# Attention value tiles widened with built-in ones columns, so one matmul gives both the weighted values and the softmax denominators; value bias reloaded per attention layer

A Trainium2 kernel in raw Bass for eight cores, reviewed for correctness before it was run.

## The reference

~~~python
import math
import jax, jax.numpy as jnp
from jax import lax
import numpy as np
D_MODEL = 1024
BATCH = 2
SEQ = 8192
DEPTH = 4
N_MIXERS = 3
N_META = 16
RMS_EPS = 1e-6
N_HEADS = 16
N_KV_HEADS = 4
HEAD_DIM = 64
GROUP = N_HEADS // N_KV_HEADS
WINDOW = 128
BLOCK = 128
N_BUCKETS = 32
MAX_DISTANCE = 128
CONV_WIDTH = 3
POOL_WINDOWS = (2, 4, 8, 16)
N_POOL_GROUPS = len(POOL_WINDOWS)
POOL_GROUP_DIM = D_MODEL // N_POOL_GROUPS
D_FF = ((8 * D_MODEL + 3 * 256 - 1) // (3 * 256)) * 256
N_ATTN = len(range(0, DEPTH, N_MIXERS))
N_CONV = len(range(1, DEPTH, N_MIXERS))
N_POOL = len(range(2, DEPTH, N_MIXERS))
kernel_name = "hybrid_swa_sink_shortconv_pool_decoder"
def rms_norm(x, g):
    xf = x.astype(jnp.float32)
    y = xf * lax.rsqrt(jnp.mean(xf * xf, axis=-1, keepdims=True) + RMS_EPS)
    return (y * g.astype(jnp.float32)).astype(x.dtype)
def rel_bucket(dist):
    max_exact = N_BUCKETS // 2
    d = jnp.maximum(dist, 0)
    df = jnp.maximum(d, 1).astype(jnp.float32)
    large = max_exact + (jnp.log(df / max_exact) / math.log(MAX_DISTANCE / max_exact)
                         * (N_BUCKETS - max_exact)).astype(jnp.int32)
    large = jnp.minimum(large, N_BUCKETS - 1)
    return jnp.where(d < max_exact, d, large)
def rel_bias(rel_table, dist):
    b = rel_table.astype(jnp.float32)[rel_bucket(dist)]
    return jnp.moveaxis(b, -1, 0)
def sliding_window_attention(h, w_qkv, b_qkv, w_o, b_o, sinks, rel_table):
    bsz, L, _ = h.shape
    S = L - N_META
    nb = S // BLOCK
    qkv = h @ w_qkv + b_qkv
    q, k, v = jnp.split(qkv, [N_HEADS * HEAD_DIM, (N_HEADS + N_KV_HEADS) * HEAD_DIM], axis=-1)
    q = q.reshape(bsz, L, N_KV_HEADS, GROUP, HEAD_DIM) * (HEAD_DIM ** -0.5)
    k = k.reshape(bsz, L, N_KV_HEADS, HEAD_DIM)
    v = v.reshape(bsz, L, N_KV_HEADS, HEAD_DIM)
    qm, qr = q[:, :N_META], q[:, N_META:]
    km, kr = k[:, :N_META], k[:, N_META:]
    vm, vr = v[:, :N_META], v[:, N_META:]
    sink = sinks.astype(jnp.float32).reshape(N_KV_HEADS, GROUP)
    im = jnp.arange(N_META)
    dist_mm = im[:, None] - im[None, :]
    s_mm = jnp.einsum('bqkgd,bmkd->bkgqm', qm, km).astype(jnp.float32)
    s_mm = s_mm + rel_bias(rel_table, dist_mm).reshape(N_KV_HEADS, GROUP, N_META, N_META)
    s_mm = jnp.where(dist_mm >= 0, s_mm, -jnp.inf)
    sink_mm = jnp.broadcast_to(sink[None, :, :, None, None], s_mm.shape[:-1] + (1,))
    p_mm = jax.nn.softmax(jnp.concatenate([s_mm, sink_mm], axis=-1), axis=-1)[..., :N_META]
    o_m = jnp.einsum('bkgqm,bmkd->bqkgd', p_mm.astype(v.dtype), vm)
    o_m = o_m.reshape(bsz, N_META, N_HEADS * HEAD_DIM)
    qb = qr.reshape(bsz, nb, BLOCK, N_KV_HEADS, GROUP, HEAD_DIM)
    kb = jnp.pad(kr, ((0, 0), (BLOCK, 0), (0, 0), (0, 0))).reshape(bsz, nb + 1, BLOCK, N_KV_HEADS, HEAD_DIM)
    vb = jnp.pad(vr, ((0, 0), (BLOCK, 0), (0, 0), (0, 0))).reshape(bsz, nb + 1, BLOCK, N_KV_HEADS, HEAD_DIM)
    k_band = jnp.concatenate([kb[:, :-1], kb[:, 1:]], axis=2)
    v_band = jnp.concatenate([vb[:, :-1], vb[:, 1:]], axis=2)
    iq = jnp.arange(BLOCK)[:, None]
    jk = jnp.arange(2 * BLOCK)[None, :]
    dist_band = BLOCK + iq - jk
    blk = jnp.arange(nb)[:, None, None]
    valid = (dist_band >= 0) & (dist_band < WINDOW) & ((blk > 0) | (jk >= BLOCK))
    bias_band = rel_bias(rel_table, dist_band).reshape(N_KV_HEADS, GROUP, BLOCK, 2 * BLOCK)
    qpos = N_META + jnp.arange(nb)[:, None] * BLOCK + jnp.arange(BLOCK)[None, :]
    dist_meta = qpos[:, :, None] - im[None, None, :]
    bias_meta = jnp.moveaxis(rel_bias(rel_table, dist_meta), 0, 1)
    bias_meta = bias_meta.reshape(nb, N_KV_HEADS, GROUP, BLOCK, N_META)
    s_band = jnp.einsum('bnqkgd,bnskd->bnkgqs', qb, k_band).astype(jnp.float32) + bias_band
    s_band = jnp.where(valid[None, :, None, None], s_band, -jnp.inf)
    s_meta = jnp.einsum('bnqkgd,bmkd->bnkgqm', qb, km).astype(jnp.float32) + bias_meta[None]
    sink_b = jnp.broadcast_to(sink[None, None, :, :, None, None], s_band.shape[:-1] + (1,))
    p = jax.nn.softmax(jnp.concatenate([s_meta, s_band, sink_b], axis=-1), axis=-1)
    p_meta = p[..., :N_META].astype(v.dtype)
    p_band = p[..., N_META:N_META + 2 * BLOCK].astype(v.dtype)
    o_r = (jnp.einsum('bnkgqm,bmkd->bnqkgd', p_meta, vm)
           + jnp.einsum('bnkgqs,bnskd->bnqkgd', p_band, v_band))
    o_r = o_r.reshape(bsz, S, N_HEADS * HEAD_DIM)
    o = jnp.concatenate([o_m, o_r], axis=1)
    return o @ w_o + b_o
def short_conv_mixer(h, w_in, conv_w, w_out):
    L = h.shape[1]
    gate_b, gate_c, u = jnp.split(h @ w_in, 3, axis=-1)
    z = gate_c * u
    zp = jnp.pad(z, ((0, 0), (CONV_WIDTH - 1, 0), (0, 0)))
    conv = sum(conv_w[t] * zp[:, t:t + L] for t in range(CONV_WIDTH))
    return (gate_b * conv) @ w_out
def pooling_mixer(h, w_pool, scale):
    bsz, L, D = h.shape
    hf = h.astype(jnp.float32).reshape(bsz, L, N_POOL_GROUPS, POOL_GROUP_DIM)
    cs = jnp.pad(lax.cumsum(hf, axis=1), ((0, 0), (1, 0), (0, 0), (0, 0)))
    t = jnp.arange(L)[:, None]
    win = jnp.array(POOL_WINDOWS, dtype=jnp.int32)[None, :]
    lo = jnp.maximum(t + 1 - win, 0)
    count = jnp.minimum(win, t + 1).astype(jnp.float32)
    lower = cs[:, lo, jnp.arange(N_POOL_GROUPS)[None, :], :]
    mix = (cs[:, 1:] - lower) / count[None, :, :, None] - hf
    out = jnp.einsum('blgc,gcd->blgd', mix.astype(h.dtype), w_pool).reshape(bsz, L, D)
    return out * scale
def swiglu(h, w_gate, w_up, w_down):
    return (jax.nn.silu(h @ w_gate) * (h @ w_up)) @ w_down
def setup_inputs(seed: int = 0) -> dict:
    key = jax.random.key(seed)
    ks = jax.random.split(key, 20)
    f32 = jnp.float32
    qkv_out = (N_HEADS + 2 * N_KV_HEADS) * HEAD_DIM
    nrm = lambda k, shape, s: jax.random.normal(k, shape, f32) * s
    return {
        "x": nrm(ks[0], (BATCH, SEQ, D_MODEL), 1.0),
        "meta_tokens": nrm(ks[1], (N_META, D_MODEL), 1.0),
        "rel_bias_table": nrm(ks[2], (N_BUCKETS, N_HEADS), 0.5),
        "norm_mix": 1.0 + nrm(ks[3], (DEPTH, D_MODEL), 0.02),
        "norm_ffn": 1.0 + nrm(ks[4], (DEPTH, D_MODEL), 0.02),
        "norm_final": 1.0 + nrm(ks[5], (D_MODEL,), 0.02),
        "attn_w_qkv": nrm(ks[6], (N_ATTN, D_MODEL, qkv_out), D_MODEL ** -0.5),
        "attn_b_qkv": nrm(ks[7], (N_ATTN, qkv_out), 0.02),
        "attn_w_o": nrm(ks[8], (N_ATTN, N_HEADS * HEAD_DIM, D_MODEL), (N_HEADS * HEAD_DIM) ** -0.5),
        "attn_b_o": nrm(ks[9], (N_ATTN, D_MODEL), 0.02),
        "attn_sinks": nrm(ks[10], (N_ATTN, N_HEADS), 1.0),
        "conv_w_in": nrm(ks[11], (N_CONV, D_MODEL, 3 * D_MODEL), D_MODEL ** -0.5),
        "conv_w": nrm(ks[12], (N_CONV, CONV_WIDTH, D_MODEL), CONV_WIDTH ** -0.5),
        "conv_w_out": nrm(ks[13], (N_CONV, D_MODEL, D_MODEL), D_MODEL ** -0.5),
        "pool_w": nrm(ks[14], (N_POOL, N_POOL_GROUPS, POOL_GROUP_DIM, POOL_GROUP_DIM), POOL_GROUP_DIM ** -0.5),
        "pool_scale": 1.0 + nrm(ks[15], (N_POOL, D_MODEL), 0.1),
        "ffn_w_gate": nrm(ks[16], (DEPTH, D_MODEL, D_FF), D_MODEL ** -0.5),
        "ffn_w_up": nrm(ks[17], (DEPTH, D_MODEL, D_FF), D_MODEL ** -0.5),
        "ffn_w_down": nrm(ks[18], (DEPTH, D_FF, D_MODEL), D_FF ** -0.5),
    }
def reference(x, meta_tokens, rel_bias_table, norm_mix, norm_ffn, norm_final,
              attn_w_qkv, attn_b_qkv, attn_w_o, attn_b_o, attn_sinks,
              conv_w_in, conv_w, conv_w_out,
              pool_w, pool_scale,
              ffn_w_gate, ffn_w_up, ffn_w_down):
    bsz = x.shape[0]
    meta = jnp.broadcast_to(meta_tokens.astype(x.dtype)[None], (bsz, N_META, D_MODEL))
    h = jnp.concatenate([meta, x], axis=1)
    for i in range(DEPTH):
        kind, j = i % N_MIXERS, i // N_MIXERS
        a = rms_norm(h, norm_mix[i])
        if kind == 0:
            m = sliding_window_attention(a, attn_w_qkv[j], attn_b_qkv[j], attn_w_o[j], attn_b_o[j],
                                         attn_sinks[j], rel_bias_table)
        elif kind == 1:
            m = short_conv_mixer(a, conv_w_in[j], conv_w[j], conv_w_out[j])
        else:
            m = pooling_mixer(a, pool_w[j], pool_scale[j])
        h = h + m.astype(h.dtype)
        h = h + swiglu(rms_norm(h, norm_ffn[i]), ffn_w_gate[i], ffn_w_up[i], ffn_w_down[i])
    h = rms_norm(h, norm_final)
    return h[:, N_META:]
~~~

## The kernel before

This version passed the check below.

Parts that the change does not touch are left out, as marked.

~~~python
import os
import numpy as np
import concourse.bass as bass
import concourse.mybir as mybir
from concourse.bass_utils import run_bass_kernel_spmd
F32 = mybir.dt.float32
BF16 = mybir.dt.bfloat16
AF = mybir.ActivationFunctionType
ALU = mybir.AluOpType
D = 1024
KC = 8
DFF = 2816
FC = 22
NMETA = 16
NHALO = 3
EPS = 1e-6
N_CORES = 8
SEQ = 8192
CHUNK = 2048
POOL_W = (2, 2, 4, 4, 8, 8, 16, 16)
SLOT_ORDER = (0, 2, 1, 3)
RING_ELEMS = 2048
NSLOT = 6
# ... lines 24 to 28 left out
_I = _Rec()
# ... lines 30 to 34 left out
class Prog:
    ENGS = ("pe", "act", "dve", "pool", "sp")
# ... lines 37 to 41 left out
    def buf(self, *key):
# ... lines 43 to 45 left out
        return b
    def op(self, eng, fn, reads=(), writes=(), inc=True, dma=None):
        raw = {}
        war = {}
# ... lines 50 to 96 left out
    def emit(self, nc, final_waits):
        sems = {}
        for k in list(self.cnt.keys()):
            sems[k] = nc.alloc_semaphore("s_" + str(k).replace(" ", "").replace("'", "").replace("(", "").replace(")", "").replace(",", "_"))
        qmap = {"pe": "tensor", "act": "scalar", "dve": "vector", "pool": "gpsimd", "sp": "sync"}
        with nc.Block() as block:
            for eng in self.ENGS:
                lst = self.q[eng]
                fw = final_waits if eng == "sp" else ()
                def body(e, lst=lst, fw=fw):
                    for waits, fn, incinfo in lst:
# ... lines 108 to 116 left out
def _arr(W):
    K, M = W.shape
# ... lines 119 to 132 left out
HCOLS = NMETA + 144 + CHUNK
LEFT = 144
XT = LEFT + 144 + CHUNK
NLAYER = 4
NPASS = 3
PASS = (
# ... lines 139 to 142 left out
NT = 768
TMAX = 416
LAST_TILES0 = ((160, 256), (416, 256))
OUT_TILES = tuple(n for _, n in LAST_TILES0) + tuple(n for p in PASS[1:] for _, n in p["tiles"])
NVS = 7
HTILES = tuple((p["c0"] + a, n, KC * (p["c0"] + a)) for p in PASS for a, n in p["tiles"])
# ... lines 149 to 152 left out
KTC = 64 + NVS * 192
SINK_ROW = 32
MASKED = -30000.0
# ... lines 156 to 161 left out
def _run(main, side=(), share=1.0):
# ... lines 163 to 166 left out
    for cost, step in main:
        step()
        done += cost
        while i < n and (i + 1) * total <= done * n * 1.0001:
            side[i]()
            i += 1
# ... lines 173 to 175 left out
def build():
    nc = bass.Bass("TRN2", target_bir_lowering=False)
    P = Prog()
    B = P.buf
    def din(name, shape):
        return nc.dram_tensor(name, list(shape), F32, kind="ExternalInput").ap()
# ... lines 182 to 190 left out
    ab_d = din("attn_b", [2, 128, 18])
    abv_d = din("attn_bv", [2, 128, 256])
    sink_d = din("attn_sink", [2, 16])
    eb_d = din("bias_band", [128, 2 * 4 * 512])
# ... lines 195 to 202 left out
    out_d = nc.dram_tensor("out", [128, KC * CHUNK], F32, kind="ExternalOutput").ap()
    def sb(name, shape, dt=F32):
        return nc.alloc_sbuf_tensor("sb_" + name, list(shape), dt)
    h_raw = sb("h", [128, KC * HCOLS])
    abm_raw = sb("abm", [128, KC * NT], BF16)
    abm = abm_raw[:].rearrange("p (k t) -> p k t", k=KC)
    abf = sb("abf", [128, KC, NT], BF16)
    qt_raw = sb("qt", [128, KC * NT], BF16)
    qt = qt_raw[:].rearrange("p (k t) -> p k t", k=KC)
    gbf_raw = sb("gbf", [128, 8 * NT], BF16)
    gbf = gbf_raw[:].rearrange("p (k t) -> p k t", k=8)
    abl = qt_raw[:, KC * 288:KC * 448].rearrange("p (k t) -> p k t", k=KC)
    kt = sb("kt", [128, 2, KTC], BF16)
    va = sb("va", [128, NVS, 256], BF16)
    vbe = sb("vbe", [128, NVS, 256], BF16)
    vbo = sb("vbo", [128, NVS, 256], BF16)
    vm = sb("vm", [NMETA, 256], BF16)
    ring = sb("ring", [128, NSLOT, RING_ELEMS], BF16)
    onesb = sb("onesb", [128, 128], BF16)
    ones64 = sb("ones64", [128, 64], BF16)
    flags = sb("flags", [128, 2])
    gam = sb("gam", [128, 9 * KC])
    epsb = sb("epsb", [128, 1])
    eb = sb("eb", [128, 2 * 4 * 512])
    ebm = qt_raw[0:64, KC * 448:KC * 448 + 512].bitcast(F32)
    attb = sb("attb", [128, 2, 18])
    attbv = sb("attbv", [128, 2, 256])
    sinkst = sb("sinkst", [128, 2 * 16])
    cw = sb("cw", [128, 3 * KC])
    psc = sb("psc", [128, KC])
    pic = sb("pic", [128, KC * NMETA])
    NSQ = 4
    LAG = 3
    sq = sb("sq", [128, NSQ, TMAX], BF16)
    sqf = sb("sqf", [128, 3, TMAX])
    rstd = sb("rstd", [128, 2, TMAX])
    sgt = sb("sgt", [128, 2, TMAX])
    rden = sb("rden", [128, 2, 256])
    scr = sb("scr", [128, 1312])
    ebf = scr[:, 0:1024]
# ... lines 243 to 247 left out
    NPT = 4
    Pt = sb("Pt", [128, NPT, 512], BF16)
    zcar = sb("zcar", [128, KC, 2])
    acar = sb("acar", [128, KC, NMETA])
    tmpb = rden[:, 0, 0:KC * NMETA].rearrange("p (k t) -> p k t", k=KC)
    ps = [nc.alloc_psum_tensor("ps%d" % i, [128, 512], F32) for i in range(8)]
    psb = [B("ps", i) for i in range(8)]
# ... lines 255 to 257 left out
    def hk(k, c0, c1):
        return [B("h", k, i) for i in _keys(c0, c1)]
    def tk(name, k, c0, c1):
        return [B(name, k, i) for i in _keys(c0, c1)]
    def tall(name, c0=0, c1=NT):
# ... lines 263 to 266 left out
    def claim(region, bufs):
        P.alias(owner.get(region, []), bufs)
        owner[region] = list(bufs)
    rot = {}
    def nxt(name, pool=(0, 1)):
        i = rot.get(name, 0)
        rot[name] = i + 1
        return pool[i % len(pool)]
    def sload(dst, src, sem, *keys):
        bs = [B(*k) for k in keys]
        P.op("sp", _I.dma_start(out=dst, in_=src), writes=bs, dma=sem)
        return bs
    claim("scr", [B("ebf")])
    hall = lambda c0, c1: [("h", k, i) for k in range(KC) for i in _keys(c0, c1)]
    def x_load(i, sem, k0=0, k1=KC, reads=()):
        c0, n, o = HTILES[i]
        d = o + (KC * LEFT if i else 0)
        P.op("sp", _I.dma_start(out=h_raw[:, o + k0 * n:o + k1 * n], in_=x_d[:, d + k0 * n:d + k1 * n]), reads=reads,
             writes=[B("h", k, j) for k in range(k0, k1) for j in _keys(c0, c0 + n)], dma=sem)
    for a in range(0, KC, 2):
        x_load(0, ("x0", a), a, a + 2)
        if a == 0:
            sload(gam[:], gam_d, "s0", ("gam",))
    small = []
    small += sload(attb[:], ab_d.rearrange("l p c -> p l c"), "s1", ("attb",))
    small += sload(attbv[:], abv_d.rearrange("l p c -> p l c"), "s1", ("attbv",))
    for r in (SINK_ROW, 64 + SINK_ROW):
        small += sload(sinkst[r:r + 1, :], sink_d.rearrange("l c -> (l c)").unsqueeze(0), "s1", ("sinkst", r))
    small += sload(flags[:], flag_d, "s1", ("flags",))
    small += sload(ebm, ebm_d, "s1", ("ebm",))
    for b in small:
        b.lw = ("s1", P.cnt["s1"])
    o = KC * HTILES[0][1]
    sload(xl, x_d[:, o:o + KC * LEFT].rearrange("p (k t) -> p k t", k=KC), "x1", ("xl",))
    x_load(1, "x2")
    sload(ebf, ebf_d, "s2", ("ebf",))
    sload(eb[:], eb_d, "s3", ("eb",))
    small = []
    small += sload(cw[:], cw_d, "s4", ("cw",))
    small += sload(psc[:], psc_d, "s4", ("psc",))
    small += sload(pic[:], pic_d, "s4", ("pic",))
    for b in small:
        b.lw = ("s4", P.cnt["s4"])
    for i in (2, 3):
        x_load(i, ("x", i))
    def load_rest():
        for i in (4, 5):
            x_load(i, ("x", i), reads=tk("gbf", 7, 0, 32))
    P.op("dve", _I.memset(onesb[:], 1.0 / 1024.0), writes=[B("onesb")])
    P.op("dve", _I.memset(ones64[:], 1.0), writes=[B("ones64")])
    P.op("dve", _I.memset(epsb[:], EPS), writes=[B("epsb")])
    P.op("dve", _I.memset(kt[:], 0.0), writes=[b for pr in range(2) for b in ktk(pr, 0, KTC)])
    P.op("dve", _I.memset(va[:, 0, :], 0.0), writes=[B("va", 0)])
    P.op("dve", _I.memset(vbe[:], 0.0), writes=[B("vbe", s) for s in range(NVS)])
    P.op("dve", _I.memset(vbo[:], 0.0), writes=[B("vbo", s) for s in range(NVS)])
    P.op("dve", _I.memset(zcar[:], 0.0), writes=[B("zcar", c) for c in range(KC)])
    P.op("dve", _I.memset(acar[:], 0.0), writes=[B("acar", c) for c in range(KC)])
    unit_ctr = [0]
    def load_unit(src_ap, nelem):
        s = unit_ctr[0] % NSLOT
        after = [B("h", KC - 1, 0)] if unit_ctr[0] == 1 else []
        unit_ctr[0] += 1
        P.op("pool", _I.dma_start(out=ring[:, s, 0:nelem], in_=src_ap), reads=after, writes=[B("ring", s)], dma=("ring", s))
        return s
    ctr = {"sq": 0, "sqf": 0, "nrm": 0}
    def norm_steps(hsrc, hkeys, n, g, dst, dkeys, quads=True):
        st = {}
        def setup():
            st["ri"] = ctr["nrm"] % 2
            st["bank"] = n_banks[0][st["ri"]]
            ctr["nrm"] += 1
            st["sq"] = {}
        def total(si, first, last):
            bank = st["bank"]
            P.op("pe", _I.matmul(ps[bank][:, 0:n], lhsT=onesb[:], rhs=sq[:, si, 0:n], start=first, stop=last),
                 reads=[B("sq", si), B("onesb")], writes=[psb[bank]], inc=True)
        def square(k):
            if k == 0:
                setup()
            if k < KC:
                si = ctr["sq"] % NSQ
                ctr["sq"] += 1
                st["sq"][k] = si
                P.op("act", _I.activation(out=sq[:, si, 0:n], in_=hsrc(k), func=AF.Square),
                     reads=hkeys(k), writes=[B("sq", si)])
            j = k - LAG
            if j >= 0:
                total(st["sq"][j], j == 0, j == KC - 1)
        def square4(k):
# ... lines 356 to 358 left out
            if k < KC:
                f = ctr["sqf"] % 3
                ctr["sqf"] += 1
                st["f"][k] = f
                P.op("act", _I.activation(out=sqf[:, f, 0:n], in_=hsrc(k), func=AF.Square),
                     reads=hkeys(k), writes=[B("sqf", f)])
            j = k - 1
            if 0 <= j < KC and j % 4:
                f = st["f"][j]
                acc = st["f"][j - 1] if j % 4 == 1 else st["acc"]
# ... lines 369 to 373 left out
                else:
                    out, key = sqf[:, f, 0:n], B("sqf", f)
                    st["acc"] = f
                P.op("dve", _I.tensor_tensor(out=out, in0=sqf[:, acc, 0:n], in1=sqf[:, f, 0:n], op=ALU.add),
                     reads=[B("sqf", acc), B("sqf", f)], writes=[key])
            if k in (6, 10):
# ... lines 380 to 423 left out
    def out_tiles(l, p):
        return LAST_TILES0 if (l == NLAYER - 1 and p == 0) else PASS[p]["tiles"]
    def norm_ffn(l, p, quads=True):
        steps = []
        for t in out_tiles(l, p):
# ... lines 429 to 431 left out
        return steps
    def h_add(p, t, m, bank, scalar_ap=None, mult=False, rd=()):
        c0 = PASS[p]["c0"] + t[0]
        n = t[1]
# ... lines 436 to 447 left out
    main_banks = [MAIN6]
    def group(bank, n, s, off, src, sname, t, nk=KC, rows=128):
        for k in range(nk):
            P.op("pe", _I.matmul(ps[bank][:, 0:n], lhsT=ring[:, s, off + k * 128:off + k * 128 + 128],
                                 rhs=src[:, k, t[0]:t[0] + t[1]], start=(k == 0), stop=(k == nk - 1)),
                 reads=[B("ring", s)] + tk(sname, k, t[0], t[0] + t[1]), writes=[psb[bank]], inc=(k == nk - 1))
    FGRP = ((0, 8), (8, 7), (15, 7))
# ... lines 455 to 493 left out
    def proj_out(l, p, kind, j):
        steps = []
        tiles = out_tiles(l, p)
        if kind == 2:
            slot = {}
            def pstep(m, t):
# ... lines 500 to 504 left out
                for cc in range(2):
                    off = cc * 256 + (m % 2) * 128
                    P.op("pe", _I.matmul(ps[bank][:, 0:t[1]], lhsT=ring[:, s, off:off + 128],
                                         rhs=qt[:, gq * 2 + cc, t[0]:t[0] + t[1]], start=(cc == 0), stop=(cc == 1)),
                         reads=[B("ring", s)] + tk("qt", gq * 2 + cc, t[0], t[0] + t[1]), writes=[psb[bank]], inc=(cc == 1))
                h_add(p, t, m, bank, scalar_ap=psc[:, m:m + 1], mult=True, rd=[B("psc")])
            for m in range(KC):
                for t in tiles:
# ... lines 513 to 528 left out
        return steps
    def bcast_last(ap, n):
        return bass.AP(ap.tensor, ap.offset, [list(d) for d in ap.ap] + [[0, n]])
    def kcol(p, pos):
        b = pos // 128
        return 192 * (b - PASS[p]["b0"]) + 64 + pos - 128 * b
    def vslot(p, b):
        return b - PASS[p]["b0"]
    def attn_in(l, j, p):
        steps = []
        tiles = PASS[p]["tiles"]
        abx, abn = in_of(l, p)
        qx, qn = q_of(l, p)
        def tables():
            if p == 0:
                if l > 0:
                    claim("scr", [B("ebf")])
                    P.op("sp", _I.dma_start(out=ebf, in_=ebf_d), writes=[B("ebf")], dma=("ebf", l))
                else:
                    P.op("act", _I.activation(out=eb[:], in_=eb[:], func=AF.Exp), reads=[B("eb")], writes=[B("eb")])
                    P.op("act", _I.activation(out=ebm, in_=ebm, func=AF.Exp), reads=[B("ebm")], writes=[B("ebm")])
                P.op("act", _I.activation(out=ebf, in_=ebf, func=AF.Exp), reads=[B("ebf")], writes=[B("ebf")])
                for par, r in ((0, SINK_ROW), (1, 64 + SINK_ROW)):
                    srow = sinkst[r:r + 1, j * 16:(j + 1) * 16]
                    sr = bcast_last(srow.rearrange("p (v g) -> p v g", v=4), 64)
                    dst = eb[r:r + 1, par * 2048:(par + 1) * 2048].rearrange("p (v c x) -> p v c x", v=4, c=2)[:, :, 1, :]
                    P.op("act", _I.activation(out=dst.rearrange("p v (g q) -> p v g q", g=4), in_=sr, func=AF.Exp),
                         reads=[B("sinkst", r), B("eb")], writes=[B("eb")])
                    P.op("act", _I.activation(out=ebf[r:r + 1, :].rearrange("p (v g q) -> p v g q", v=4, g=4), in_=sr, func=AF.Exp),
                         reads=[B("sinkst", r), B("ebf")], writes=[B("ebf")])
                if l == 0:
                    r = SINK_ROW
                    srow = sinkst[r:r + 1, j * 16:(j + 1) * 16]
                    P.op("act", _I.activation(out=ebm[r:r + 1, :].rearrange("p (a q) -> p a q", a=16), in_=bcast_last(srow, NMETA), func=AF.Exp),
                         reads=[B("sinkst", r), B("ebm")], writes=[B("ebm")])
        def prelude():
            if p > 0:
                pp = PASS[p - 1]
                nb = PASS[p]["b0"] + 1 - pp["b0"]
                c = 64 + (nb - 1) * 192
                P.op("dve", _I.tensor_copy(out=kt[:, :, 64:192], in_=kt[:, :, c:c + 128]),
                     reads=[b for pr in range(2) for b in ktk(pr, c, c + 128)],
                     writes=[b for pr in range(2) for b in ktk(pr, 64, 192)])
                P.op("dve", _I.tensor_copy(out=va[:, 0, :], in_=va[:, nb - 1, :]),
                     reads=[B("va", nb - 1)], writes=[B("va", 0)])
        slot = {}
        def qstep(c, t):
            if c // 2 not in slot:
                slot[c // 2] = load_unit(aq_d[j, c // 2], 2 * KC * 128)
            bank = nxt("main", main_banks[0])
            group(bank, t[1], slot[c // 2], (c % 2) * KC * 128, abx, abn, t)
            P.op("act", _I.activation(out=qx[:, c, t[0]:t[0] + t[1]], in_=ps[bank][:, 0:t[1]], func=AF.Identity,
                                      bias=attb[:, j, c:c + 1], scale=1.0),
                 reads=[psb[bank], B("attb")], writes=tk(qn, c, t[0], t[0] + t[1]))
        def kstep(pr, t, left=False):
            if "k" not in slot:
                slot["k"] = load_unit(ak_d[j], 2 * KC * 128)
            bank = nxt("main", main_banks[0])
            if left:
                for k in range(KC):
                    off = pr * KC * 128 + k * 128
                    P.op("pe", _I.matmul(ps[bank][:, 0:LEFT], lhsT=ring[:, slot["k"], off:off + 128], rhs=abl[:, k, 0:LEFT],
                                         start=(k == 0), stop=(k == KC - 1)),
                         reads=[B("ring", slot["k"]), B("abl")], writes=[psb[bank]], inc=(k == KC - 1))
                a, n, pos = 0, LEFT, -LEFT - 144
            else:
                group(bank, t[1], slot["k"], pr * KC * 128, abx, abn, t)
                a, n, pos = 0, t[1], PASS[p]["c0"] + t[0] - (NMETA + 144)
                if p == 0 and t[0] == 0:
                    src = ps[bank][:, 0:NMETA]
                    src = bass.AP(src.tensor, src.offset, [list(src.ap[0]), [0, NVS + 1], [1, NMETA]])
                    d0 = kt[:, pr, 0:NMETA]
                    dst = bass.AP(d0.tensor, d0.offset, [list(d0.ap[0]), [192, NVS + 1], [1, NMETA]])
                    P.op("act", _I.activation(out=dst, in_=src, func=AF.Identity, bias=attb[:, j, 8 + pr:9 + pr], scale=1.0),
                         reads=[psb[bank], B("attb")], writes=[B("kt", pr, 3 * i) for i in range(NVS + 1)])
                    a, pos = NMETA, pos + NMETA
            while a < n:
                c = kcol(p, pos)
                if pos % 128 == 0 and n - a >= 128:
                    nb = (n - a) // 128
                    d0 = kt[:, pr, c:c + 128]
                    dst = bass.AP(d0.tensor, d0.offset, [list(d0.ap[0]), [192, nb], [1, 128]])
                    src = ps[bank][:, a:a + nb * 128].rearrange("p (b t) -> p b t", b=nb)
                    keys = [x for i in range(nb) for x in ktk(pr, c + 192 * i, c + 192 * i + 128)]
                    w = nb * 128
                else:
                    w = min(n - a, 128 - pos % 128)
                    dst, src, keys = kt[:, pr, c:c + w], ps[bank][:, a:a + w], ktk(pr, c, c + w)
                P.op("act", _I.activation(out=dst, in_=src, func=AF.Identity, bias=attb[:, j, 8 + pr:9 + pr], scale=1.0),
                     reads=[psb[bank], B("attb")], writes=keys)
                a, pos = a + w, pos + w
        def vmm(lhs, lkeys, r0, rows):
            if "v" not in slot:
                slot["v"] = load_unit(av_d[j], KC * 256)
            s = slot["v"]
            bank = nxt("main", main_banks[0])
            for k in range(KC):
                P.op("pe", _I.matmul(ps[bank][r0:r0 + rows, 0:256], lhsT=lhs(k), rhs=ring[:, s, k * 256:(k + 1) * 256],
                                     start=(k == 0), stop=(k == KC - 1)),
                     reads=[B("ring", s)] + lkeys(k), writes=[psb[bank]], inc=(k == KC - 1))
            return bank
        def vmeta():
            bank = vmm(lambda k: abx[:, k, 0:NMETA], lambda k: tk(abn, k, 0, NMETA), 0, NMETA)
            P.op("dve", _I.tensor_tensor(out=vm[:], in0=ps[bank][0:NMETA, 0:256], in1=attbv[0:NMETA, j, :], op=ALU.add),
                 reads=[psb[bank], B("attbv")], writes=[B("vm")])
            src = bass.AP(vm[:].tensor, vm[:].offset, [list(vm[:].ap[0]), [0, NVS], [1, 256]])
            P.op("dve", _I.tensor_copy(out=vbe[0:NMETA, :, :], in_=src), reads=[B("vm")], writes=[B("vbe", s) for s in range(NVS)])
            P.op("dve", _I.tensor_copy(out=vbo[64:64 + NMETA, :, :], in_=src), reads=[B("vm")], writes=[B("vbo", s) for s in range(NVS)])
        def vstep(b):
            r0, rows = 0, 128
            if l == 0 and p == 0 and b < -1:
                if b == -3:
                    r0, rows, c = 96, 32, 0
                else:
                    c = 32
                bank = vmm(lambda k: abl[:, k, c:c + rows], lambda k: [B("abl")], r0, rows)
            else:
                c = 160 + 128 * b if p == 0 else 128 * (b - PASS[p]["b0"] - 1)
                bank = vmm(lambda k: abx[:, k, c:c + 128], lambda k: tk(abn, k, c, c + 128), 0, 128)
            s = vslot(p, b)
            P.op("dve", _I.tensor_tensor(out=va[r0:r0 + rows, s, :], in0=ps[bank][r0:r0 + rows, 0:256],
                                         in1=attbv[r0:r0 + rows, j, :], op=ALU.add),
                 reads=[psb[bank], B("attbv")], writes=[B("va", s)])
        def vspread(s0, s1):
            if s1 <= s0:
                return
            P.op("dve", _I.tensor_copy(out=vbo[0:64, s0:s1, :], in_=va[64:128, s0:s1, :]),
                 reads=[B("va", s) for s in range(s0, s1)], writes=[B("vbo", s) for s in range(s0, s1)])
            P.op("dve", _I.tensor_copy(out=vbe[64:128, s0:s1, :], in_=va[0:64, s0:s1, :]),
                 reads=[B("va", s) for s in range(s0, s1)], writes=[B("vbe", s) for s in range(s0, s1)])
        if l == 0 and p == 0:
            parts = []
            for ti, t in enumerate(tiles):
                part = [(8 * t[1], lambda c=c, t=t: qstep(c, t)) for c in range(KC)]
                for pr in range(2):
                    part.append((8 * t[1], lambda pr=pr, t=t: kstep(pr, t)))
                    if ti == 0:
                        part.append((8 * LEFT, lambda pr=pr: kstep(pr, None, True)))
                if ti == 0:
                    part.append((2048, vmeta))
                blocks = range(-3, 2) if ti == 0 else range(2, 4)
# ... lines 670 to 688 left out
        for b in blocks:
            steps.append((2048, lambda b=b: vstep(b)))
        s0 = vslot(p, blocks[0]) if p == 0 else 0
        steps.append((0, lambda: vspread(s0, vslot(p, blocks[-1]) + 1)))
        return [head, steps]
    def attn_items(l, p):
        items = []
        if p == 0 and l == 0:
            items.append(("m", 0, 0, NMETA))
            items += [(-3, pr, 16, 16) for pr in range(2)]
        j0, j1 = PASS[p]["hb"]
        if p == 0 and l > 0:
            j0 = 0
        for jb in range(j0, j1):
            items += [(jb, pr, _hbcol(p, jb), 64) for pr in range(2)]
        return items
    def attn_core(l, p, items):
        qx, qn = q_of(l, p)
        def ktap(hf, pr, c):
            return kt[hf * 64:(hf + 1) * 64, pr, c:c + 128]
        def front(it):
            jb, pr, qc, nq = it
            st = {"it": it}
            W = 4 * nq
            sb_ = [nxt("S", s_banks[0]), nxt("S", s_banks[0])]
            pb = [nxt("pt", range(NPT)) for _ in range(2)]
            st["pb"] = pb
            par = jb % 2
            if par == 0:
# ... lines 718 to 720 left out
            for ch in range(2):
                for hf in range(2):
                    w = ktap(hf, pr, cols[ch])
                    rk = ktk(pr, cols[ch], cols[ch] + 128)
                    P.op("pe", _I.matmul(ps[sb_[hf]][:, ch * 256:ch * 256 + W].rearrange("p (g q) -> p g q", g=4), lhsT=w,
                                         rhs=qx[hf * 64:(hf + 1) * 64, 4 * pr:4 * pr + 4, qc:qc + nq], start=True, stop=True),
                         reads=rk + [x for c in range(4) for x in tk(qn, 4 * pr + c, qc, qc + nq)],
                         writes=[psb[sb_[hf]]], inc=(ch == 1))
            for hf in range(2):
                kv = 2 * pr + hf
                bank = sb_[hf]
                S = ps[bank][:, 0:512] if nq == 64 else ps[bank][:, 0:512].rearrange("p (c w) -> p c w", c=2)[:, :, 0:W]
                P.op("act", _I.activation(out=S, in_=S, func=AF.Exp, scale=0.125), reads=[psb[bank]], writes=[psb[bank]])
            st["sb"] = sb_
            return st
        def weigh(st):
            jb, pr, qc, nq = st["it"]
            W = 4 * nq
            sb_, pb = st["sb"], st["pb"]
            par = jb % 2
            o = 64 - nq
            for hf in range(2):
                kv = 2 * pr + hf
                bank = sb_[hf]
                e0 = (par * 4 + kv) * 512
                def mul(r0, r1, c0, c1, tab, tkey, scalar=None):
                    if scalar is None:
                        P.op("dve", _I.tensor_tensor(out=Pt[r0:r1, pb[hf], c0:c1], in0=ps[bank][r0:r1, c0:c1], in1=tab, op=ALU.mult),
                             reads=[psb[bank], B(tkey)], writes=[B("Pt", pb[hf])])
                    else:
                        P.op("dve", _I.scalar_tensor_tensor(out=Pt[r0:r1, pb[hf], c0:c1], in0=ps[bank][r0:r1, c0:c1],
                                                            scalar=flags[r0:r1, 1:2], in1=tab, op0=ALU.mult, op1=ALU.mult),
                             reads=[psb[bank], B(tkey), B("flags")], writes=[B("Pt", pb[hf])])
                ebA = eb[:, e0:e0 + 256]
                ebB = eb[:, e0 + 256:e0 + 512]
                ef = ebf[:, kv * 256:(kv + 1) * 256]
                if p == 0 and jb == 0:
                    mul(0, 128, 0, 256, ebA, "eb", True)
                    mul(0, 64, 256, 512, ef[0:64], "ebf")
                    mul(64, 128, 256, 512, ebB[64:128], "eb")
                elif p == 0 and jb == 1:
                    mul(0, 128, 0, 256, ebA, "eb")
                    mul(0, 64, 256, 512, ebB[0:64], "eb", True)
                    mul(64, 128, 256, 512, ef[64:128], "ebf")
                elif nq == 64:
                    mul(0, 128, 0, 512, eb[:, e0:e0 + 512], "eb")
                else:
                    src = ps[bank][:, 0:512].rearrange("p (c w) -> p c w", c=2)
                    dst = Pt[:, pb[hf], :].rearrange("p (c w) -> p c w", c=2)
                    tab = eb[:, e0:e0 + 512].rearrange("p (c g q) -> p c g q", c=2, g=4)
                    for ch in range(2):
                        P.op("dve", _I.tensor_tensor(out=dst[:, ch, 0:W].rearrange("p (g q) -> p g q", g=4),
                                                     in0=src[:, ch, 0:W].rearrange("p (g q) -> p g q", g=4),
                                                     in1=tab[:, ch, :, o:64], op=ALU.mult),
                             reads=[psb[bank], B("eb")], writes=[B("Pt", pb[hf])])
            if par == 0:
                st["va"] = vslot(p, jb // 2 - 1)
                st["vb"] = (vbe, "vbe", vslot(p, jb // 2))
            else:
                st["va"] = vslot(p, jb // 2)
                st["vb"] = (vbo, "vbo", vslot(p, jb // 2 - 1))
        def mid(st):
            jb, pr, qc, nq = st["it"]
            W = 4 * nq
            ob = nxt("O", o_banks[0])
            st["ob"] = ob
            vt, vn, vs = st["vb"]
            for what in range(2):
                for ch in range(2):
                    for hf in range(2):
                        kv = 2 * pr + hf
                        if what == 1:
                            w, rk = ones64[:], [B("ones64")]
                        elif ch == 0:
                            w, rk = va[:, st["va"], kv * 64:(kv + 1) * 64], [B("va", st["va"])]
                        else:
                            w, rk = vt[:, vs, kv * 64:(kv + 1) * 64], [B(vn, vs)]
                        P.op("pe", _I.matmul(ps[ob][hf * 64:(hf + 1) * 64, what * 256:what * 256 + W], lhsT=w,
                                             rhs=Pt[:, st["pb"][hf], ch * 256:ch * 256 + W], start=(ch == 0), stop=(ch == 1)),
                             reads=rk + [B("Pt", st["pb"][hf])], writes=[psb[ob]], inc=(what == 1 and ch == 1 and hf == 1))
            invert(st, W, 256)
        def invert(st, W, c):
            ob = st["ob"]
            ri = nxt("rden")
            st["ri"] = ri
            P.op("act", _I.activation(out=rden[:, ri, 0:W], in_=ps[ob][:, c:c + W], func=AF.Ln),
                 reads=[psb[ob]], writes=[B("rden", ri)])
            P.op("act", _I.activation(out=rden[:, ri, 0:W], in_=rden[:, ri, 0:W], func=AF.Exp, scale=-1.0),
                 reads=[B("rden", ri)], writes=[B("rden", ri)])
        def back(st):
            jb, pr, qc, nq = st["it"]
            W = 4 * nq
            ob, ri = st["ob"], st["ri"]
            if jb == "m":
                W, chunks = 128, range(8)
            else:
                chunks = range(4 * pr, 4 * pr + 4)
            P.op("dve", _I.tensor_tensor(out=qx[:, chunks[0]:chunks[-1] + 1, qc:qc + nq],
                                         in0=ps[ob][:, 0:W].rearrange("p (g q) -> p g q", q=nq),
                                         in1=rden[:, ri, 0:W].rearrange("p (g q) -> p g q", q=nq), op=ALU.mult),
                 reads=[psb[ob], B("rden", ri)], writes=[x for c in chunks for x in tk(qn, c, qc, qc + nq)])
        def front_m(it):
            st = {"it": it}
            sb_ = [nxt("S", s_banks[0]), nxt("S", s_banks[0])]
            pb = [nxt("pt", range(NPT)) for _ in range(2)]
            st["pb"] = pb
            for pr in range(2):
                for hf in range(2):
                    P.op("pe", _I.matmul(ps[sb_[hf]][0:64, pr * 64:(pr + 1) * 64].rearrange("p (g q) -> p g q", g=4),
                                         lhsT=kt[hf * 64:(hf + 1) * 64, pr, 0:64],
                                         rhs=qx[hf * 64:(hf + 1) * 64, 4 * pr:4 * pr + 4, 0:NMETA], start=True, stop=True),
                         reads=ktk(pr, 0, 64) + [x for c in range(4) for x in tk(qn, 4 * pr + c, 0, NMETA)],
                         writes=[psb[sb_[hf]]], inc=(pr == 1))
            for hf in range(2):
                S = ps[sb_[hf]][0:64, 0:128]
                P.op("act", _I.activation(out=S, in_=S, func=AF.Exp, scale=0.125), reads=[psb[sb_[hf]]], writes=[psb[sb_[hf]]])
            st["sb"] = sb_
            return st
        def weigh_m(st):
            sb_, pb = st["sb"], st["pb"]
            for hf in range(2):
                S = ps[sb_[hf]][0:64, 0:128]
                for pr in range(2):
                    kv = 2 * pr + hf
                    P.op("dve", _I.tensor_tensor(out=Pt[0:64, pb[hf], pr * 64:(pr + 1) * 64], in0=S[:, pr * 64:(pr + 1) * 64],
                                                 in1=ebm[:, kv * 64:(kv + 1) * 64], op=ALU.mult),
                         reads=[psb[sb_[hf]], B("ebm")], writes=[B("Pt", pb[hf])])
        def mid_m(st):
            ob = nxt("O", o_banks[0])
            st["ob"] = ob
            for what in range(2):
                for pr in range(2):
                    for hf in range(2):
                        kv = 2 * pr + hf
                        w = vbe[0:64, 0, kv * 64:(kv + 1) * 64] if what == 0 else ones64[0:64, :]
                        P.op("pe", _I.matmul(ps[ob][hf * 64:(hf + 1) * 64, what * 256 + pr * 64:what * 256 + (pr + 1) * 64], lhsT=w,
                                             rhs=Pt[0:64, st["pb"][hf], pr * 64:(pr + 1) * 64], start=True, stop=True),
                             reads=[B("vbe", 0), B("ones64"), B("Pt", st["pb"][hf])], writes=[psb[ob]],
                             inc=(what == 1 and pr == 1 and hf == 1))
            invert(st, 128, 256)
        states = {}
        n = len(items)
        def first(i):
            if i < n:
                states[i] = (front_m if items[i][0] == "m" else front)(items[i])
            if 0 <= i - 2 < n:
                back(states[i - 2])
        def second(i):
            if i < n:
                (weigh_m if items[i][0] == "m" else weigh)(states[i])
            if 0 <= i - 1 < n:
                (mid_m if items[i - 1][0] == "m" else mid)(states[i - 1])
        return [lambda i=i, f=f: f(i) for i in range(n + 2) for f in (first, second)]
    def conv_in(l, p):
# ... lines 875 to 879 left out
        def step(c, ti, t):
# ... lines 881 to 890 left out
            si = nxt("sgt")
            P.op("act", _I.copy(out=sgt[:, si, 0:n], in_=ps[bU][:, 0:n]), reads=[psb[bU]], writes=[B("sgt", si)])
            P.op("dve", _I.tensor_copy(out=zt[:, 0:2], in_=zcar[:, c, :]), reads=[B("zcar", c)], writes=[B("zt")])
            P.op("dve", _I.tensor_tensor(out=zt[:, 2:2 + n], in0=ps[bC][:, 0:n], in1=sgt[:, si, 0:n], op=ALU.mult),
                 reads=[psb[bC], B("sgt", si)], writes=[B("zt")])
            P.op("dve", _I.tensor_copy(out=zcar[:, c, :], in_=zt[:, n:n + 2]), reads=[B("zt")], writes=[B("zcar", c)])
            P.op("dve", _I.tensor_scalar_mul(out=cacc[:, 0:n], in0=zt[:, 0:n], scalar1=cw[:, c:c + 1]),
                 reads=[B("zt"), B("cw")], writes=[B("cacc")])
            for tap in (1, 2):
                P.op("dve", _I.scalar_tensor_tensor(out=cacc[:, 0:n], in0=zt[:, tap:tap + n],
                                                    scalar=cw[:, tap * KC + c:tap * KC + c + 1], in1=cacc[:, 0:n],
                                                    op0=ALU.mult, op1=ALU.add),
                     reads=[B("zt"), B("cw"), B("cacc")], writes=[B("cacc")])
            P.op("dve", _I.tensor_tensor(out=qt[:, c, t[0]:t[0] + n], in0=ps[bB][:, 0:n], in1=cacc[:, 0:n], op=ALU.mult),
                 reads=[psb[bB], B("cacc")], writes=tk("qt", c, t[0], t[0] + n))
        steps.append((0, prelude))
        for c in range(KC):
# ... lines 908 to 910 left out
    def pool_mix(l, p):
# ... lines 912 to 915 left out
        def chunk(k, t, src, keys, st):
            n = t[1]
            W = NMETA + n
# ... lines 919 to 964 left out
    out_sems = []
    def final(p, regions, quads=True):
        parts = []
        for t, r in zip(out_tiles(NLAYER - 1, p), regions):
# ... lines 969 to 987 left out
    N = NLAYER * NPASS
# ... lines 989 to 1196 left out
_NC_CACHE = {}
# ... lines 1198 to 1223 left out
~~~

## The change

Each value tile now stores, per pair of KV heads, the first head's 64 columns, 64 columns of ones and the second head's 64 columns. A 128-column slice of it is a stationary operand that produces weighted values on one half of the partitions and denominators on the other, so the separate matmuls against `ones64` disappear and each item needs half as many. `invert` and `back` read the halves accordingly. To pay for the wider tiles, `ones64` is dropped and `attbv` holds one layer's bias, fetched again when the second attention layer starts.

~~~diff
--- before.py
+++ after.py
@@ -212,22 +212,19 @@
     gbf_raw = sb("gbf", [128, 8 * NT], BF16)
     gbf = gbf_raw[:].rearrange("p (k t) -> p k t", k=8)
     abl = qt_raw[:, KC * 288:KC * 448].rearrange("p (k t) -> p k t", k=KC)
     kt = sb("kt", [128, 2, KTC], BF16)
-    va = sb("va", [128, NVS, 256], BF16)
-    vbe = sb("vbe", [128, NVS, 256], BF16)
-    vbo = sb("vbo", [128, NVS, 256], BF16)
+    va, vbe, vbo = [sb(x, [128, NVS, 2, 192], BF16) for x in ("va", "vbe", "vbo")]
     vm = sb("vm", [NMETA, 256], BF16)
     ring = sb("ring", [128, NSLOT, RING_ELEMS], BF16)
     onesb = sb("onesb", [128, 128], BF16)
-    ones64 = sb("ones64", [128, 64], BF16)
     flags = sb("flags", [128, 2])
     gam = sb("gam", [128, 9 * KC])
     epsb = sb("epsb", [128, 1])
     eb = sb("eb", [128, 2 * 4 * 512])
     ebm = qt_raw[0:64, KC * 448:KC * 448 + 512].bitcast(F32)
     attb = sb("attb", [128, 2, 18])
-    attbv = sb("attbv", [128, 2, 256])
+    attbv = sb("attbv", [128, 256])
     sinkst = sb("sinkst", [128, 2 * 16])
     cw = sb("cw", [128, 3 * KC])
     psc = sb("psc", [128, KC])
     pic = sb("pic", [128, KC * NMETA])
@@ -288,9 +285,9 @@
         if a == 0:
             sload(gam[:], gam_d, "s0", ("gam",))
     small = []
     small += sload(attb[:], ab_d.rearrange("l p c -> p l c"), "s1", ("attb",))
-    small += sload(attbv[:], abv_d.rearrange("l p c -> p l c"), "s1", ("attbv",))
+    small += sload(attbv[:], abv_d[0], "s1", ("attbv",))
     for r in (SINK_ROW, 64 + SINK_ROW):
         small += sload(sinkst[r:r + 1, :], sink_d.rearrange("l c -> (l c)").unsqueeze(0), "s1", ("sinkst", r))
     small += sload(flags[:], flag_d, "s1", ("flags",))
     small += sload(ebm, ebm_d, "s1", ("ebm",))
@@ -312,14 +309,13 @@
     def load_rest():
         for i in (4, 5):
             x_load(i, ("x", i), reads=tk("gbf", 7, 0, 32))
     P.op("dve", _I.memset(onesb[:], 1.0 / 1024.0), writes=[B("onesb")])
-    P.op("dve", _I.memset(ones64[:], 1.0), writes=[B("ones64")])
     P.op("dve", _I.memset(epsb[:], EPS), writes=[B("epsb")])
     P.op("dve", _I.memset(kt[:], 0.0), writes=[b for pr in range(2) for b in ktk(pr, 0, KTC)])
-    P.op("dve", _I.memset(va[:, 0, :], 0.0), writes=[B("va", 0)])
-    P.op("dve", _I.memset(vbe[:], 0.0), writes=[B("vbe", s) for s in range(NVS)])
-    P.op("dve", _I.memset(vbo[:], 0.0), writes=[B("vbo", s) for s in range(NVS)])
+    for v, name in ((va, "va"), (vbe, "vbe"), (vbo, "vbo")):
+        P.op("dve", _I.memset(v[:], 0.0), writes=[B(name, s) for s in range(NVS)])
+        P.op("dve", _I.memset(v[:, :, :, 64:128], 1.0), writes=[B(name, s) for s in range(NVS)])
     P.op("dve", _I.memset(zcar[:], 0.0), writes=[B("zcar", c) for c in range(KC)])
     P.op("dve", _I.memset(acar[:], 0.0), writes=[B("acar", c) for c in range(KC)])
     unit_ctr = [0]
     def load_unit(src_ap, nelem):
@@ -543,8 +539,9 @@
             if p == 0:
                 if l > 0:
                     claim("scr", [B("ebf")])
                     P.op("sp", _I.dma_start(out=ebf, in_=ebf_d), writes=[B("ebf")], dma=("ebf", l))
+                    P.op("sp", _I.dma_start(out=attbv[:], in_=abv_d[j]), writes=[B("attbv")], dma=("attbv", l))
                 else:
                     P.op("act", _I.activation(out=eb[:], in_=eb[:], func=AF.Exp), reads=[B("eb")], writes=[B("eb")])
                     P.op("act", _I.activation(out=ebm, in_=ebm, func=AF.Exp), reads=[B("ebm")], writes=[B("ebm")])
                 P.op("act", _I.activation(out=ebf, in_=ebf, func=AF.Exp), reads=[B("ebf")], writes=[B("ebf")])
@@ -568,9 +565,9 @@
                 c = 64 + (nb - 1) * 192
                 P.op("dve", _I.tensor_copy(out=kt[:, :, 64:192], in_=kt[:, :, c:c + 128]),
                      reads=[b for pr in range(2) for b in ktk(pr, c, c + 128)],
                      writes=[b for pr in range(2) for b in ktk(pr, 64, 192)])
-                P.op("dve", _I.tensor_copy(out=va[:, 0, :], in_=va[:, nb - 1, :]),
+                P.op("dve", _I.tensor_copy(out=va[:, 0, :, :], in_=va[:, nb - 1, :, :]),
                      reads=[B("va", nb - 1)], writes=[B("va", 0)])
         slot = {}
         def qstep(c, t):
             if c // 2 not in slot:
@@ -628,13 +625,17 @@
                      reads=[B("ring", s)] + lkeys(k), writes=[psb[bank]], inc=(k == KC - 1))
             return bank
         def vmeta():
             bank = vmm(lambda k: abx[:, k, 0:NMETA], lambda k: tk(abn, k, 0, NMETA), 0, NMETA)
-            P.op("dve", _I.tensor_tensor(out=vm[:], in0=ps[bank][0:NMETA, 0:256], in1=attbv[0:NMETA, j, :], op=ALU.add),
+            P.op("dve", _I.tensor_tensor(out=vm[:], in0=ps[bank][0:NMETA, 0:256], in1=attbv[0:NMETA, :], op=ALU.add),
                  reads=[psb[bank], B("attbv")], writes=[B("vm")])
-            src = bass.AP(vm[:].tensor, vm[:].offset, [list(vm[:].ap[0]), [0, NVS], [1, 256]])
-            P.op("dve", _I.tensor_copy(out=vbe[0:NMETA, :, :], in_=src), reads=[B("vm")], writes=[B("vbe", s) for s in range(NVS)])
-            P.op("dve", _I.tensor_copy(out=vbo[64:64 + NMETA, :, :], in_=src), reads=[B("vm")], writes=[B("vbo", s) for s in range(NVS)])
+            for hf in range(2):
+                src = vm[:, hf * 64:hf * 64 + 64]
+                src = bass.AP(src.tensor, src.offset, [list(src.ap[0]), [0, NVS], [128, 2], [1, 64]])
+                P.op("dve", _I.tensor_copy(out=vbe[0:NMETA, :, :, hf * 128:hf * 128 + 64], in_=src),
+                     reads=[B("vm")], writes=[B("vbe", s) for s in range(NVS)])
+                P.op("dve", _I.tensor_copy(out=vbo[64:64 + NMETA, :, :, hf * 128:hf * 128 + 64], in_=src),
+                     reads=[B("vm")], writes=[B("vbo", s) for s in range(NVS)])
         def vstep(b):
             r0, rows = 0, 128
             if l == 0 and p == 0 and b < -1:
                 if b == -3:
@@ -645,17 +646,20 @@
             else:
                 c = 160 + 128 * b if p == 0 else 128 * (b - PASS[p]["b0"] - 1)
                 bank = vmm(lambda k: abx[:, k, c:c + 128], lambda k: tk(abn, k, c, c + 128), 0, 128)
             s = vslot(p, b)
-            P.op("dve", _I.tensor_tensor(out=va[r0:r0 + rows, s, :], in0=ps[bank][r0:r0 + rows, 0:256],
-                                         in1=attbv[r0:r0 + rows, j, :], op=ALU.add),
+            d0 = va[r0:r0 + rows, s, 0, 0:64]
+            dst = bass.AP(d0.tensor, d0.offset, [list(d0.ap[0]), [192, 2], [128, 2], [1, 64]])
+            four = lambda ap: ap.rearrange("p (a b c) -> p a b c", a=2, b=2)
+            P.op("dve", _I.tensor_tensor(out=dst, in0=four(ps[bank][r0:r0 + rows, 0:256]),
+                                         in1=four(attbv[r0:r0 + rows, :]), op=ALU.add),
                  reads=[psb[bank], B("attbv")], writes=[B("va", s)])
         def vspread(s0, s1):
             if s1 <= s0:
                 return
-            P.op("dve", _I.tensor_copy(out=vbo[0:64, s0:s1, :], in_=va[64:128, s0:s1, :]),
+            P.op("dve", _I.tensor_copy(out=vbo[0:64, s0:s1, :, :], in_=va[64:128, s0:s1, :, :]),
                  reads=[B("va", s) for s in range(s0, s1)], writes=[B("vbo", s) for s in range(s0, s1)])
-            P.op("dve", _I.tensor_copy(out=vbe[64:128, s0:s1, :], in_=va[0:64, s0:s1, :]),
+            P.op("dve", _I.tensor_copy(out=vbe[64:128, s0:s1, :, :], in_=va[0:64, s0:s1, :, :]),
                  reads=[B("va", s) for s in range(s0, s1)], writes=[B("vbe", s) for s in range(s0, s1)])
         if l == 0 and p == 0:
             parts = []
             for ti, t in enumerate(tiles):
@@ -784,28 +788,23 @@
             W = 4 * nq
             ob = nxt("O", o_banks[0])
             st["ob"] = ob
             vt, vn, vs = st["vb"]
-            for what in range(2):
+            for hf in range(2):
                 for ch in range(2):
-                    for hf in range(2):
-                        kv = 2 * pr + hf
-                        if what == 1:
-                            w, rk = ones64[:], [B("ones64")]
-                        elif ch == 0:
-                            w, rk = va[:, st["va"], kv * 64:(kv + 1) * 64], [B("va", st["va"])]
-                        else:
-                            w, rk = vt[:, vs, kv * 64:(kv + 1) * 64], [B(vn, vs)]
-                        P.op("pe", _I.matmul(ps[ob][hf * 64:(hf + 1) * 64, what * 256:what * 256 + W], lhsT=w,
-                                             rhs=Pt[:, st["pb"][hf], ch * 256:ch * 256 + W], start=(ch == 0), stop=(ch == 1)),
-                             reads=rk + [B("Pt", st["pb"][hf])], writes=[psb[ob]], inc=(what == 1 and ch == 1 and hf == 1))
-            invert(st, W, 256)
-        def invert(st, W, c):
+                    v, name, slot = (va, "va", st["va"]) if ch == 0 else (vt, vn, vs)
+                    P.op("pe", _I.matmul(ps[ob][:, hf * 256:hf * 256 + W], lhsT=v[:, slot, pr, hf * 64:hf * 64 + 128],
+                                         rhs=Pt[:, st["pb"][hf], ch * 256:ch * 256 + W], start=(ch == 0), stop=(ch == 1)),
+                         reads=[B(name, slot), B("Pt", st["pb"][hf])], writes=[psb[ob]], inc=(ch == 1 and hf == 1))
+            invert(st, W)
+        def invert(st, W):
             ob = st["ob"]
             ri = nxt("rden")
             st["ri"] = ri
-            P.op("act", _I.activation(out=rden[:, ri, 0:W], in_=ps[ob][:, c:c + W], func=AF.Ln),
-                 reads=[psb[ob]], writes=[B("rden", ri)])
+            for hf in range(2):
+                o = 64 - 64 * hf
+                P.op("act", _I.activation(out=rden[hf * 64:hf * 64 + 64, ri, 0:W], in_=ps[ob][o:o + 64, hf * 256:hf * 256 + W], func=AF.Ln),
+                     reads=[psb[ob]], writes=[B("rden", ri)])
             P.op("act", _I.activation(out=rden[:, ri, 0:W], in_=rden[:, ri, 0:W], func=AF.Exp, scale=-1.0),
                  reads=[B("rden", ri)], writes=[B("rden", ri)])
         def back(st):
             jb, pr, qc, nq = st["it"]
@@ -814,12 +813,14 @@
             if jb == "m":
                 W, chunks = 128, range(8)
             else:
                 chunks = range(4 * pr, 4 * pr + 4)
-            P.op("dve", _I.tensor_tensor(out=qx[:, chunks[0]:chunks[-1] + 1, qc:qc + nq],
-                                         in0=ps[ob][:, 0:W].rearrange("p (g q) -> p g q", q=nq),
-                                         in1=rden[:, ri, 0:W].rearrange("p (g q) -> p g q", q=nq), op=ALU.mult),
-                 reads=[psb[ob], B("rden", ri)], writes=[x for c in chunks for x in tk(qn, c, qc, qc + nq)])
+            for hf in range(2):
+                r = slice(hf * 64, hf * 64 + 64)
+                P.op("dve", _I.tensor_tensor(out=qx[r, chunks[0]:chunks[-1] + 1, qc:qc + nq],
+                                             in0=ps[ob][r, hf * 256:hf * 256 + W].rearrange("p (g q) -> p g q", q=nq),
+                                             in1=rden[r, ri, 0:W].rearrange("p (g q) -> p g q", q=nq), op=ALU.mult),
+                     reads=[psb[ob], B("rden", ri)], writes=[x for c in chunks for x in tk(qn, c, qc, qc + nq)])
         def front_m(it):
             st = {"it": it}
             sb_ = [nxt("S", s_banks[0]), nxt("S", s_banks[0])]
             pb = [nxt("pt", range(NPT)) for _ in range(2)]
@@ -847,18 +848,15 @@
                          reads=[psb[sb_[hf]], B("ebm")], writes=[B("Pt", pb[hf])])
         def mid_m(st):
             ob = nxt("O", o_banks[0])
             st["ob"] = ob
-            for what in range(2):
+            for hf in range(2):
                 for pr in range(2):
-                    for hf in range(2):
-                        kv = 2 * pr + hf
-                        w = vbe[0:64, 0, kv * 64:(kv + 1) * 64] if what == 0 else ones64[0:64, :]
-                        P.op("pe", _I.matmul(ps[ob][hf * 64:(hf + 1) * 64, what * 256 + pr * 64:what * 256 + (pr + 1) * 64], lhsT=w,
-                                             rhs=Pt[0:64, st["pb"][hf], pr * 64:(pr + 1) * 64], start=True, stop=True),
-                             reads=[B("vbe", 0), B("ones64"), B("Pt", st["pb"][hf])], writes=[psb[ob]],
-                             inc=(what == 1 and pr == 1 and hf == 1))
-            invert(st, 128, 256)
+                    c = hf * 256 + pr * 64
+                    P.op("pe", _I.matmul(ps[ob][:, c:c + 64], lhsT=vbe[0:64, 0, pr, hf * 64:hf * 64 + 128],
+                                         rhs=Pt[0:64, st["pb"][hf], pr * 64:(pr + 1) * 64], start=True, stop=True),
+                         reads=[B("vbe", 0), B("Pt", st["pb"][hf])], writes=[psb[ob]], inc=(pr == 1 and hf == 1))
+            invert(st, 128)
         states = {}
         n = len(items)
         def first(i):
             if i < n:
~~~

## The check

The check is the build for the chip, then a run in the instruction-level simulator with its race detector on. The run must end, and the outputs must be finite and agree with the reference within bounds. The ways it can end:

A. it passes
B. a data race: two accesses to the same memory (SBUF, PSUM or DRAM) that nothing orders, a PSUM bank conflict among them
C. a semaphore race: a wait that different increments can meet, or an increment or clear that is not ordered with a wait and can change what the wait sees
D. deadlock or hang: instructions wait on each other for ever, whether the build finds the cycle, the simulator stops, or the run times out
E. NaN or inf turns up in an output or on the way
F. wrong values: finite, but they differ from the reference by more than the check allows
G. a read of memory that was never written or still holds another tile's data, or an access out of bounds
H. the build refuses the kernel: no space, an operand or instruction that the hardware rules do not allow, or a check of the builder such as low-precision accumulation
I. the chip stops the program with an error

## The review, before the run

**Layout.** A row of `[2, 192]` per slot holds V(2pr) at 0:64, ones at 64:128 and V(2pr+1) at 128:192.
- The slice `hf * 64:hf * 64 + 128` is [V, ones] for hf=0 and [ones, V] for hf=1. Values land on partitions `hf*64..`, denominators on the other half.
- `invert` uses `o = 64 - 64 * hf`, reads columns `hf * 256` and writes `rden` on the value rows. `back` multiplies those rows with the same columns. This agrees.
- In `mid_m`, `c = hf * 256 + pr * 64` fills 128 columns per half, which is eight chunks of 16. This agrees.

**Do the ones survive?**
- `vstep` writes `[192, 2], [128, 2], [1, 64]` from column 0, touching only 0:64 and 128:192.
- `vmeta` writes `hf * 128:hf * 128 + 64`. Its source offset is `hf*64` with step 128, which is kv=2pr+hf; the last element is 255 of 256.
- `vspread` and the carry in `prelude` copy whole rows, ones onto ones.
- `va` is now memset in all seven slots, so no ones column is read unwritten.
- Filler and sink rows have V=0 and ones=1, so the sink still counts only in the denominator.

**PSUM.** In `mid` the hf=0 group is complete (ch 0, 1) before the hf=1 `start` clears the bank's bits. The clear leaves data alone, as the Trainium skill's PSUM page states, and hf=0 adds nothing afterwards. Each group is at most 256 columns in one 2 KiB bank. The single increment on the last matmul covers all four. `psb[ob]` still orders PE against the two Ln reads and against the two DVE reads.

**Partial writes under one key.** The two Ln writes to `rden` and the two `back` writes to `qx` cover disjoint partitions and come from one in-order engine. A later consumer waits for the second, which implies the first. The first of each pair carries the cross-engine wait.

**Memset pair.** `memset(v[:], 0.0)` followed by `memset(v[:, :, :, 64:128], 1.0)` is an overlapping DVE write after write with no reads listed. The body of `P.op` is hidden. The sink writes list `B("eb")` as a read, so it is not certain that a plain same-engine WAW produces a wait. DVE is in order, so the values are likely right; but if no wait stands between the two, the race detector could object.

**attbv.** Layer 3's DMA writes `B("attbv")`, so it waits for the layer-0 readers, and later `vstep` calls wait for it on a fresh key. All three passes of layer 3 use j=1. This needs `tables` to be emitted before `vmeta` and `vstep`; the call is in omitted lines, but a setup step belongs early.

**Operands.** The Ln moves 64 partitions between halves. Existing DVE copies such as `vbo[0:64]` from `va[64:128]` do the same, and starts 0 and 64 are legal. `back` has one PSUM and one SBUF input. Free patterns have at most three dimensions.

**SBUF space, the least trusted place.**
- The value tiles grow from 10752 to 16128 bytes per partition. Dropping `ones64` returns 128 bytes and halving `attbv` returns 1024, so the net is +4224.
- The visible allocations sum to about 212476 bytes: `h` 70656, four 12288 tiles, `ring` 24576, `eb` 16384, value tiles 16128, and the rest.
- The Trainium skill's SBUF page leaves about 208 KiB, or 212992 bytes. That is a few hundred bytes spare, enough for small padding.
- It fits only if the hidden lines after `ebf` are views. Without the `attbv` cut the total would exceed the limit, which suggests the cut was sized for this.

**Numerics.** Ones are exact in bf16, and the denominators sum the same `Pt` rows as before.

A 76%, B 6%, C 1%, D 1%, E 1%, F 5%, G 1%, H 8%, I 1%

Forecast: A

## The result

The version passed the check. It also gave the right result on a Trainium2 chip.

## Why

The risk sits in four places: PSUM groups that now span all partitions, ones columns that share a row with the values, one bias tile for two layers, and SBUF space.

**PSUM accumulation.** Before the change each matmul in `mid` wrote `ps[ob][hf * 64:(hf + 1) * 64, ...]`. The two `hf` groups lay in different quadrants of the bank, so the order `for ch` outside, `for hf` inside was safe. Now every output is `ps[ob][:, hf * 256:hf * 256 + W]`, on all four quadrants.

The loops were turned to match: `for hf in range(2):` encloses `for ch in range(2):`. The hf=0 group runs `start` (ch 0) and then accumulates (ch 1). Only then does hf=1 issue its `start`, which clears written-bits over the bank and leaves the data of columns 0:256 alone.

The small slip is to keep the old nesting. The order would be hf0 start, hf1 start, hf0 ch1, hf1 ch1. The second start would clear the bits that hf0 had set. On the chip the hf0 ch1 matmul would then overwrite, and hf0's `va` part would be lost from values and denominators alike, giving finite wrong numbers (not run).

**Halves.** The slice `v[:, slot, pr, hf * 64:hf * 64 + 128]` is [V, ones] for hf=0 and [ones, V] for hf=1. Denominators are therefore on partitions 64:128, then 0:64. `o = 64 - 64 * hf` selects exactly those, and the Ln writes them to `rden[hf * 64:hf * 64 + 64, ...]`, the value rows. `back` multiplies the same rows with columns `hf * 256`. Without the swap, `invert` would take the logarithm of weighted values, which can be negative (not run).

**Ones columns.** They are set to one by `memset(v[:, :, :, 64:128], 1.0)`, after the zero memset of the whole tile. `vstep` reaches columns 0:64 and 128:192 through `[192, 2], [128, 2], [1, 64]`, and `vmeta` through `hf * 128:hf * 128 + 64`. `vspread` and the `prelude` carry copy whole rows, so ones land on ones.

The ones memset of `va` had to reach all slots; the zero memset, before on slot 0 alone, now covers them too. `vstep` no longer fills a whole row, and a slot left at zero in those columns would add nothing to the denominators (not run). Sink rows keep V=0 and ones=1, so the sink still counts in the denominator only.

**One bias tile.** The layer-3 fetch sits in `tables` under `if p == 0` and writes `B("attbv")`, the key that every reader lists. It is right only if all layer-0 passes are emitted before it and layer 3's `vstep` calls after it; the calls are in omitted lines. The same function already rewrites the sink rows of `eb` once per layer under that condition, so the earlier version relied on the first half of that order too.

**Space.** The visible allocations come to 212476 bytes per partition, against about 208 KiB. With `attbv` at its old size the sum would be 213500. The build accepted the kernel, so the fit is settled. That the old size would have been refused is not run.

**Partial writes.** The paired Ln writes, the paired `back` writes and the two memsets each run on one in-order engine under the same keys. The race detector raised nothing. How `P.op` turns a same-engine write after write into waits is not settled by the code above, and no run isolates any of these places.

## On a chip

The Trainium skill's page "VectorE: DVE Perf Modes" states that a Vector instruction can read stale bytes that the preceding one wrote when no semaphore stands between them, which would be a question for dependent pairs such as `vstep` then `vspread` if they had no wait. Here the version also gave the right result on a Trainium2 chip, which answers the question for that run and says nothing of timing.

## The review in hindsight

The forecast of A was right. The step that decided it was tracing the slice per `hf` into partitions and columns, together with "the hf=0 group is complete (ch 0, 1) before the hf=1 `start` clears the bank's bits".

That step names the safe order but not that the previous nesting, `ch` outside `hf`, would now be wrong. That contrast is the sharpest point of the change, since outputs went from two quadrants to four.

On `attbv` the review says the DMA "waits for the layer-0 readers", which takes for granted that every layer-0 pass is emitted earlier. The visible `if p == 0` around the sink-row writes in `tables` would have supported this.

The SBUF sum was correct, and the 8% on H was a fair price for so few spare bytes. The doubt about the overlapping memsets came to nothing.

## What to carry to other kernels

When a matmul output is widened to more partitions, recheck the order of accumulation groups in its bank: groups that were independent in separate quadrants can now clear each other's written-bits, so each must finish before the next `start`. When constants are packed into a data tile, list every writer of that tile and show by its access pattern that, once the constants are set, it skips their columns or writes the same constants there, and that every slot is initialised. When a tile grows, add up the bytes per partition against the usable SBUF.
